# Low weight parts moved from GpSimd to VectorE, and the late adaLN bias folded into the first partial product from preloaded rows

A Trainium2 kernel in raw Bass, reviewed for correctness before it was run.

## The reference

~~~python
import math
import jax
import jax.numpy as jnp
from jax import lax
import numpy as np
D_MODEL = 1024
BATCH = 1
SEQ = 256
DEPTH = 1
HEAD_DIM = D_MODEL // 16
N_FOX_HEADS = 8
N_MOBA_HEADS = 8
FOX_WIDTH = N_FOX_HEADS * HEAD_DIM
MOBA_WIDTH = N_MOBA_HEADS * HEAD_DIM
IN_COLS = 3 * FOX_WIDTH + N_FOX_HEADS + 3 * MOBA_WIDTH + 2 * D_MODEL
Q_BLOCK = 128
MOBA_BLOCK = 256
MOBA_TOPK = 3
MOBA_Q_CHUNK = 32
PEER_HEADS = 8
PEER_N_KEYS = 128
PEER_N_EXPERTS = PEER_N_KEYS * PEER_N_KEYS
PEER_TOPK = 16
PEER_QUERY_DIM = 256
PEER_HALF = PEER_QUERY_DIM // 2
PEER_TOKEN_CHUNK = 128
EPS = 1e-6
NEG = -1e30
kernel_name = "hybrid_fox_moba_peer_adaln_block"
def rms_norm(x, g):
    xf = x.astype(jnp.float32)
    y = xf * lax.rsqrt(jnp.mean(xf * xf, axis=-1, keepdims=True) + EPS)
    return (y * g.astype(jnp.float32)).astype(x.dtype)
def fox_attention(q, k, v, log_f):
    B, H, S, d = q.shape
    F = jnp.cumsum(log_f, axis=-1)
    nq = S // Q_BLOCK
    qb = q.reshape(B, H, nq, Q_BLOCK, d).transpose(2, 0, 1, 3, 4)
    Fq = F.reshape(B, H, nq, Q_BLOCK).transpose(2, 0, 1, 3)
    kpos = jnp.arange(S)
    scale = d ** -0.5
    def block(args):
        qi, Fi, i = args
        s = jnp.einsum('bhqd,bhkd->bhqk', qi, k).astype(jnp.float32) * scale
        s = s + Fi[..., None] - F[:, :, None, :]
        qpos = i * Q_BLOCK + jnp.arange(Q_BLOCK)
        s = jnp.where(kpos[None, :] <= qpos[:, None], s, NEG)
        p = jax.nn.softmax(s, axis=-1).astype(v.dtype)
        return jnp.einsum('bhqk,bhkd->bhqd', p, v)
    out = lax.map(block, (qb, Fq, jnp.arange(nq)))
    return out.transpose(1, 2, 0, 3, 4).reshape(B, H, S, d)
def moba_attention(q, k, v, slopes):
    B, H, S, d = q.shape
    nb = -(-S // MOBA_BLOCK)
    s_pad = nb * MOBA_BLOCK
    pad = ((0, 0), (0, 0), (0, s_pad - S), (0, 0))
    qp, kp, vp = jnp.pad(q, pad), jnp.pad(k, pad), jnp.pad(v, pad)
    kb = kp.reshape(B, H, nb, MOBA_BLOCK, d)
    vb = vp.reshape(B, H, nb, MOBA_BLOCK, d)
    k_mean = jnp.mean(kb.astype(jnp.float32), axis=3)
    n_sel = min(MOBA_TOPK, nb - 1)
    C = MOBA_Q_CHUNK
    nc = s_pad // C
    qc = qp.reshape(B, H, nc, C, d).transpose(2, 0, 1, 3, 4)
    scale = d ** -0.5
    offs = jnp.arange(MOBA_BLOCK)
    b_idx = jnp.arange(B)[:, None, None, None]
    h_idx = jnp.arange(H)[None, :, None, None]
    slope4 = slopes.astype(jnp.float32)[None, :, None, None]
    slope5 = slope4[..., None]
    def chunk(args):
        qi, ci = args
        t0 = ci * C
        bt = t0 // MOBA_BLOCK
        qpos = t0 + jnp.arange(C)
        k_own = lax.dynamic_index_in_dim(kb, bt, axis=2, keepdims=False)
        v_own = lax.dynamic_index_in_dim(vb, bt, axis=2, keepdims=False)
        own_pos = bt * MOBA_BLOCK + offs
        dist_own = (qpos[:, None] - own_pos[None, :]).astype(jnp.float32)
        s_own = jnp.einsum('bhqd,bhkd->bhqk', qi, k_own).astype(jnp.float32) * scale - slope4 * dist_own
        s_own = jnp.where(dist_own >= 0, s_own, NEG)
        if n_sel == 0:
            p = jax.nn.softmax(s_own, axis=-1).astype(v.dtype)
            return jnp.einsum('bhqk,bhkd->bhqd', p, v_own)
        gate = jnp.einsum('bhqd,bhnd->bhqn', qi.astype(jnp.float32), k_mean)
        gate = jnp.where(jnp.arange(nb) < bt, gate, NEG)
        _, sel = lax.top_k(gate, n_sel)
        k_g = kb[b_idx, h_idx, sel]
        v_g = vb[b_idx, h_idx, sel]
        sel_pos = sel[..., None] * MOBA_BLOCK + offs
        dist_sel = (qpos[None, None, :, None, None] - sel_pos).astype(jnp.float32)
        s_sel = jnp.einsum('bhqd,bhqnkd->bhqnk', qi, k_g).astype(jnp.float32) * scale - slope5 * dist_sel
        s_sel = jnp.where((sel < bt)[..., None], s_sel, NEG)
        logits = jnp.concatenate([s_sel.reshape(B, H, C, n_sel * MOBA_BLOCK), s_own], axis=-1)
        p = jax.nn.softmax(logits, axis=-1).astype(v.dtype)
        p_sel = p[..., :n_sel * MOBA_BLOCK].reshape(B, H, C, n_sel, MOBA_BLOCK)
        p_own = p[..., n_sel * MOBA_BLOCK:]
        return (jnp.einsum('bhqnk,bhqnkd->bhqd', p_sel, v_g)
                + jnp.einsum('bhqk,bhkd->bhqd', p_own, v_own))
    out = lax.map(chunk, (qc, jnp.arange(nc)))
    return out.transpose(1, 2, 0, 3, 4).reshape(B, H, s_pad, d)[:, :, :S]
def peer_ffn(h, w_q, sub_keys, u_tab, v_tab):
    B, S, D = h.shape
    T = B * S
    ht = h.reshape(T, D)
    q = (ht @ w_q).reshape(T, PEER_HEADS, 2, PEER_HALF)
    sc = jnp.einsum('thpc,hpnc->thpn', q, sub_keys).astype(jnp.float32)
    s1, i1 = lax.top_k(sc[:, :, 0], PEER_TOPK)
    s2, i2 = lax.top_k(sc[:, :, 1], PEER_TOPK)
    cand = (s1[..., :, None] + s2[..., None, :]).reshape(T, PEER_HEADS, PEER_TOPK * PEER_TOPK)
    cand_id = (i1[..., :, None] * PEER_N_KEYS + i2[..., None, :]).reshape(T, PEER_HEADS, PEER_TOPK * PEER_TOPK)
    top_s, pos = lax.top_k(cand, PEER_TOPK)
    eid = jnp.take_along_axis(cand_id, pos, axis=-1)
    g = jax.nn.softmax(top_s, axis=-1).astype(h.dtype)
    nc = T // PEER_TOKEN_CHUNK
    def chunk(args):
        hc, ec, gc = args
        a = jnp.einsum('cd,chkd->chk', hc, u_tab[ec])
        w = gc * jax.nn.gelu(a)
        return jnp.einsum('chk,chkd->cd', w, v_tab[ec])
    y = lax.map(chunk, (ht.reshape(nc, PEER_TOKEN_CHUNK, D),
                        eid.reshape(nc, PEER_TOKEN_CHUNK, PEER_HEADS, PEER_TOPK),
                        g.reshape(nc, PEER_TOKEN_CHUNK, PEER_HEADS, PEER_TOPK)))
    return y.reshape(B, S, D)
def setup_inputs(seed: int = 0) -> dict:
    key = jax.random.key(seed)
    ks = jax.random.split(key, 20)
    D = D_MODEL
    nrm = lambda k, shape, s: jax.random.normal(k, shape, jnp.float32) * s
    return {
        "x": nrm(ks[0], (BATCH, SEQ, D), 1.0),
        "c": nrm(ks[1], (BATCH, D), 1.0),
        "w_ada": nrm(ks[2], (DEPTH, D, 6 * D), D ** -0.5),
        "b_ada": nrm(ks[3], (DEPTH, 6 * D), 0.02),
        "norm1_g": 1.0 + nrm(ks[4], (DEPTH, D), 0.05),
        "w_in": nrm(ks[5], (DEPTH, D, IN_COLS), D ** -0.5),
        "b_fgate": jnp.linspace(1.0, 4.0, N_FOX_HEADS, dtype=jnp.float32)[None, :] + nrm(ks[6], (DEPTH, N_FOX_HEADS), 0.1),
        "fox_q_g": 1.0 + nrm(ks[7], (DEPTH, HEAD_DIM), 0.05),
        "fox_k_g": 1.0 + nrm(ks[8], (DEPTH, HEAD_DIM), 0.05),
        "moba_q_g": 1.0 + nrm(ks[9], (DEPTH, HEAD_DIM), 0.05),
        "moba_k_g": 1.0 + nrm(ks[10], (DEPTH, HEAD_DIM), 0.05),
        "w_up_fox": nrm(ks[11], (DEPTH, FOX_WIDTH, D), FOX_WIDTH ** -0.5),
        "w_up_moba": nrm(ks[12], (DEPTH, MOBA_WIDTH, D), MOBA_WIDTH ** -0.5),
        "w_out": nrm(ks[13], (DEPTH, D, D), D ** -0.5),
        "norm2_g": 1.0 + nrm(ks[14], (DEPTH, D), 0.05),
        "w_peer_q": nrm(ks[15], (DEPTH, D, PEER_HEADS * PEER_QUERY_DIM), D ** -0.5),
        "peer_sub_keys": nrm(ks[16], (DEPTH, PEER_HEADS, 2, PEER_N_KEYS, PEER_HALF), PEER_HALF ** -0.5),
        "peer_u": nrm(ks[17], (DEPTH, PEER_N_EXPERTS, D), D ** -0.5),
        "peer_v": nrm(ks[18], (DEPTH, PEER_N_EXPERTS, D), (PEER_HEADS * PEER_TOPK) ** -0.5),
    }
def reference(x, c, w_ada, b_ada, norm1_g, w_in, b_fgate, fox_q_g, fox_k_g, moba_q_g, moba_k_g,
              w_up_fox, w_up_moba, w_out, norm2_g, w_peer_q, peer_sub_keys, peer_u, peer_v):
    B, S, D = x.shape
    slopes = 2.0 ** (-8.0 * jnp.arange(1, N_MOBA_HEADS + 1, dtype=jnp.float32) / N_MOBA_HEADS)
    split_at = list(np.cumsum([FOX_WIDTH, FOX_WIDTH, FOX_WIDTH, N_FOX_HEADS,
                               MOBA_WIDTH, MOBA_WIDTH, MOBA_WIDTH, D_MODEL]))
    def heads(t, n_h):
        return t.reshape(B, S, n_h, HEAD_DIM).transpose(0, 2, 1, 3)
    def merge_heads(t):
        return t.transpose(0, 2, 1, 3).reshape(B, S, -1)
    silu_c = jax.nn.silu(c)
    for l in range(DEPTH):
        mod = (silu_c @ w_ada[l] + b_ada[l])[:, None, :]
        shift1, scale1, gate1, shift2, scale2, gate2 = jnp.split(mod, 6, axis=-1)
        h = rms_norm(x, norm1_g[l]) * (1.0 + scale1) + shift1
        z = h @ w_in[l]
        q_a, k_a, v_a, f_a, q_b, k_b, v_b, g_a, g_b = jnp.split(z, split_at, axis=-1)
        q_a = rms_norm(heads(q_a, N_FOX_HEADS), fox_q_g[l])
        k_a = rms_norm(heads(k_a, N_FOX_HEADS), fox_k_g[l])
        log_f = jax.nn.log_sigmoid((f_a + b_fgate[l]).astype(jnp.float32)).transpose(0, 2, 1)
        y_a = merge_heads(fox_attention(q_a, k_a, heads(v_a, N_FOX_HEADS), log_f))
        q_b = rms_norm(heads(q_b, N_MOBA_HEADS), moba_q_g[l])
        k_b = rms_norm(heads(k_b, N_MOBA_HEADS), moba_k_g[l])
        y_b = merge_heads(moba_attention(q_b, k_b, heads(v_b, N_MOBA_HEADS), slopes))
        mixed = jax.nn.sigmoid(g_a) * (y_a @ w_up_fox[l]) + jax.nn.sigmoid(g_b) * (y_b @ w_up_moba[l])
        x = x + gate1 * (mixed @ w_out[l])
        h2 = rms_norm(x, norm2_g[l]) * (1.0 + scale2) + shift2
        x = x + gate2 * peer_ffn(h2, w_peer_q[l], peer_sub_keys[l], peer_u[l], peer_v[l])
    return x
_drawn_inputs = setup_inputs
def setup_inputs(seed=0):
    import zlib
    import numpy as np
    out = dict(_drawn_inputs(seed))
    spreads = {}
    factors = {'b_ada': 3.555,
     'norm1_g': 3.81,
     'fox_q_g': 8.0,
     'fox_k_g': 8.0,
     'moba_q_g': 8.0,
     'moba_k_g': 8.0,
     'norm2_g': 7.963}
    for name, (base, spread) in spreads.items():
        noise = np.random.default_rng([zlib.crc32(name.encode()), seed]).standard_normal(out[name].shape)
        drawn = base * np.exp(spread * noise) if base else spread * noise
        out[name] = jnp.asarray(drawn.astype(out[name].dtype))
    for name, factor in factors.items():
        out[name] = (out[name] * factor).astype(out[name].dtype)
    return out
~~~

## The kernel before

This version passed the check below.

Parts that the change does not touch are left out, as marked.

~~~python
from contextlib import ExitStack
import concourse.bass as bass
from concourse import mybir
F32 = mybir.dt.float32
F32R = mybir.dt.float32r
U32 = mybir.dt.uint32
I32 = mybir.dt.int32
ALU = mybir.AluOpType
ACT = mybir.ActivationFunctionType
AX_X = mybir.AxisListType.X
P = 128
EPS = 1e-6
NEG = -1e30
HD = 64
HEADS = 8
TOPK = 16
LISTS = 2 * HEADS
WIDE = 4
NARROW = 4
NCAND = WIDE * TOPK + (TOPK - WIDE) * NARROW
NW = 4
NL = 2
NLO = 4
NU = 8
NV = 8
ND = 8
DVE_ROWS = (NV, NV + 2, NV + 4)
NB = 6
NS = 4
QA, VA, KA, QB, KB, VB = range(6)
NZ_QKV = 6
STEPS = HEADS + 3
NZ = 10
ADA = 12
ADA_FIRST = 4
ADA_SPLIT = 6
ADA_LATE = {8: 10, 16: 11}
ADA_LATE_FIRST = min(ADA_LATE.values())
PAIRS = TOPK // 2
GROUPS = [[(0, 1), (1, 1), (2, 2), (4, 2), (6, 2)], [(0, 2), (2, 2), (4, 2), (6, 2)]]
SLOT = {"choice": ((None, None, 7, 11, 15), (59, 63, 67, 71)), "attention": 18, "up": 35, "out": 45, "scores": 55}
ATTENTION_SLOTS = 16
# ... lines 43 to 82 left out
def z_order(tiles):
    items = ["f"]
    behind = []
    for c in range(NZ_QKV):
        items += [("z", c, t) for t in range(tiles)]
        items += behind
        behind = [("qkT", c, t) for t in range(tiles)] if c in (QA, KA, QB, KB) else []
        if c == KA:
            items.append("Fcol")
        if c:
            items.append(("ada", ADA_FIRST + c - 1))
    return items + behind + [("ada", ADA_FIRST + NZ_QKV - 1)]
def gate_blocks(u, total):
    return range(u * total // (2 * STEPS), (u + 1) * total // (2 * STEPS))
def block_kernel(nc, x, c, w_ada, b_ada, norm1_g, w_in, b_fgate, fox_q_g, fox_k_g, moba_q_g, moba_k_g,
                 w_up_fox, w_up_moba, w_out, norm2_g, w_peer_q, peer_sub_keys, peer_u, peer_v, out):
    T, D = x.shape[1], x.shape[2]
    TILES = T // P
    KD = D // P
    HALF = D // 2
    NG = TILES * HEADS
    GW = HEADS * HD
    F_AT = 3 * GW
    z_at = [0, 2 * GW, GW] + [F_AT + HEADS + n * GW for n in range(NZ - 3)]
    slopes = [2.0 ** (-8.0 * (h + 1) / HEADS) for h in range(HEADS)]
    plan = psum_plan(TILES)
    assert TILES == 2 and KD == 8 and GW == 512
    chunks = [("ada", n) for n in range(ADA_FIRST)]
    for n in range(ADA - ADA_FIRST):
        chunks += [("z", n), ("ada", ADA_FIRST + n)]
    chunks += [("z", n) for n in range(ADA - ADA_FIRST, NZ)]
    chunks += [("up", 0), ("up", 1), ("out", 0), ("out", 1), ("sk", 0)] + [("peer", n) for n in range(4)]
    chunk_no = {key: n for n, key in enumerate(chunks)}
    late = [("up", c, g) for c in range(2) for g in range(2)]
    late += [("out", n) for n in range(4)] + [("peer", n) for n in range(8)]
    late_no = {key: n for n, key in enumerate(late)}
    with ExitStack() as ctx:
        def sb(name, shape, dt=F32):
            return ctx.enter_context(nc.sbuf_tensor(name, shape, dt))
        def sem(name):
            return ctx.enter_context(nc.semaphore(name))
        ring = sb("ring", [P, NW, KD, 512])
        uv = ring[:].rearrange("p a k n -> p (a k n)").rearrange("p (s d) -> p s d", d=D)
        u_at = (max(n for n, key in enumerate(chunks) if key == ("peer", 0)) % NW) * (8 * 512 // D)
        def u_row(k):
            return uv[:, (u_at + k % NU) % (NU + NV), :]
        def v_row(k):
            return uv[:, (u_at + NU + k % NV) % (NU + NV), :]
        with ExitStack() as first:
            def sb_first(name, shape):
                return first.enter_context(nc.sbuf_tensor(name, shape, F32R))
            hT_hi = sb_first("hT_hi", [P, KD, T])
            hT_lo = sb_first("hT_lo", [P, KD, T])
            w_hi = sb_first("w_hi", [P, KD, 512])
            w_lo = sb_first("w_lo", [P, NLO, 512])
        late_ring = sb("late_ring", [P, NL, 2048])
        sc = sb("sc", [P, LISTS * P])
# ... lines 140 to 147 left out
        h2 = gates[:, 0, :, :].rearrange("p a n -> p (a n)").rearrange("p (t d) -> p t d", t=TILES)
        rows = sb("rows", [P, 4, D])
        score = sb("score", [P, NS, T])
        pT = sb("pT", [P, 2, TILES, P])
# ... lines 152 to 162 left out
        raw = sb("raw", [72, P])
        cols = sb("cols", [P, 72])
        gain = sb("gain", [P, 4])
        group_no = {(t, n): n + t * len(GROUPS[0]) for t in range(TILES) for n in range(len(GROUPS[t]))}
        sums_first = score[:].rearrange("p a n -> p (a n)")[:, 0:D].rearrange("p (a n) -> p a n", a=2)
        sums = wide[:].rearrange("p (a n) -> p a n", a=2)
        silu = sb("silu", [P, KD])
        mod = sb("mod", [P, 16])
        a1 = sb("a1", [P, KD])
# ... lines 172 to 177 left out
        fcol = sb("fcol", [P, TILES, HEADS])
        ident = sb("ident", [P, P])
        ones = sb("ones", [P, P])
        mask = sb("mask", [P, T])
# ... lines 182 to 187 left out
        nrm = sb("nrm", [P, 4, TILES * HEADS])
        mx = sb("mx", [P, 2, HEADS])
        rsum = sb("rsum", [P, 2, HEADS])
        v16 = sb("v16", [P, LISTS, TOPK])
        i16 = sb("i16", [P, LISTS, TOPK], U32)
        tv = sb("tv", [P, HEADS, TOPK])
        pos = sb("pos", [P, HEADS * TOPK], U32)
        gsum = sb("gsum", [P, 2, HEADS])
        g_sb = sb("g_sb", [P, NG * TOPK])
        eid = sb("eid", [P, NG * TOPK], I32)
        idx = sb("idx", [P, 3, TOPK], I32)
        adot = sb("adot", [P, 2, TOPK])
        gel = sb("gel", [P, TOPK])
        ew = sb("ew", [P, 2, TOPK])
        banks = [ctx.enter_context(nc.psum_tensor(f"bank{b}", [P, 512], F32)) for b in range(NB)]
        ps_y = ctx.enter_context(nc.psum_tensor("ps_y", [P, D], F32))
        s_c = sem("c_loaded")
        s_small = sem("small_loaded")
        s_x = sem("x_loaded")
        s_chunk = [sem(f"chunk_landed{n}") for n in range(NW)]
        s_late = [sem(f"late_landed{n}") for n in range(NL)]
        s_misc = sem("gains_and_forget_weights_loaded")
        s_acc = sem("ada_partials_ready")
        s_summed = sem("ada_partials_summed")
        s_a1 = sem("norm1_factors_ready")
        s_gate = sem("gate_product_ready")
        s_gz = sem("gate_logits_ready")
        s_sigmoid = sem("gate_ready")
        s_const = sem("constants_ready")
        s_pool = sem("pool_step")
        s_dve = sem("dve_step")
        s_item = sem("psum_item_ready")
        s_bank = [sem(f"bank_read{b}") for b in range(NB)]
        s_sig = sem("sigmoid_c_ready")
        s_silu = sem("silu_ready")
        s_sq = sem("squares_ready")
        s_var = sem("variance_ready")
        s_root = sem("root_ready")
        s_xn = sem("row_ready_for_transpose")
        s_fneg = sem("minus_abs_f_ready")
        s_fexp = sem("exp_f_ready")
        s_fone = sem("one_plus_exp_ready")
        s_fln = sem("log_ready")
# ... lines 231 to 241 left out
        s_turned_read = sem("q_or_k_in_sbuf")
        s_w_hi = sem("weights_hi_ready")
        s_w_lo = sem("weights_lo_ready")
        s_w_used = sem("weight_block_multiplied")
        s_x1 = sem("x1_ready")
# ... lines 247 to 264 left out
        s_stored = sem("stored")
        turned_no = {key: n for n, key in enumerate(("qkT", a, t) for a in (QA, KA, QB, KB) for t in range(TILES))}
        def bank(key):
            if key in turned_no:
# ... lines 269 to 271 left out
        def await_item(eng, key):
            if key in turned_no:
                eng.wait_ge(s_turned, turned_no[key] + 1)
            else:
                eng.wait_ge(s_item, plan[key] + 1)
        def read(ins, key):
            return ins.then_inc(s_turned_read if key in turned_no else s_bank[plan[key] % NB], 1)
        def await_read(eng, key):
            if key in turned_no:
                eng.wait_ge(s_turned_read, turned_no[key] + 1)
            else:
                eng.wait_ge(s_bank[plan[key] % NB], plan[key] // NB + 1)
        def await_chunk_read(eng, n):
            what, m = chunks[n]
            if what == "ada" and m < ADA_FIRST:
                if m < ADA_FIRST - 1:
                    eng.wait_ge(s_summed, m + 1)
                else:
                    await_item(eng, "ada_cols")
            elif what == "ada":
# ... lines 292 to 298 left out
            elif what == "peer":
                await_item(eng, ("qp", 0, 2 * m + 1))
            else:
                eng.wait_ge(s_w_lo, (m + 1) * KD)
        def await_block(eng, n, k):
            if k < KD - 1:
                eng.wait_ge(s_w_used, n * (KD - 1) + k + 1)
            elif n < NZ_QKV:
                await_item(eng, ("z", n, TILES - 1))
            else:
                eng.wait_ge(s_gate, (n - NZ_QKV + 1) * TILES)
        def gates_done(u):
            return [n // KD * TILES + t for n in gate_blocks(u, 4 * KD) if n % KD == KD - 1 for t in range(TILES)]
        def late_user(no):
            what = late[no]
            return {"up": ("up", 1) + what[1:], "out": ("o", 1) + what[1:], "peer": ("qp", 1) + what[1:]}[what[0]]
        block = ctx.enter_context(nc.Block())
        @block.sync
        def _(sp):
            def late_chunk(no):
                if no >= NL:
                    await_item(sp, late_user(no - NL))
                what = late[no]
                dst = late_ring[:, no % NL, :]
                if what[0] == "up":
                    src = (w_up_fox, w_up_moba)[what[2]][0].rearrange("(k p) n -> p k n", p=P)
                    src = src[:, :, what[1] * 512:(what[1] + 1) * 512]
                    dst = dst.rearrange("p (k n) -> p k n", n=512)
                else:
                    src = (w_out if what[0] == "out" else w_peer_q)[0].rearrange("(k p) n -> p k n", p=P)
                    src = src[:, :, what[1] * 256:(what[1] + 1) * 256]
                    dst = dst.rearrange("p (k n) -> p k n", n=256)
                sp.dma_start(dst, src).then_inc(s_late[no % NL], 16)
            def chunk(n):
                what, m = chunks[n]
                if n >= NW:
                    await_chunk_read(sp, n - NW)
                dst = ring[:, n % NW, :, :]
                if what == "sk":
                    src = peer_sub_keys[0].rearrange("h q n c -> n (h q) c")
                    dst = dst[:, 0:4, :].rearrange("p k (l c) -> p (k l) c", c=P)
                elif what == "up":
                    src = (w_up_fox, w_up_moba)[m][0].rearrange("(k p) n -> p k n", p=P)
                    dst = dst.rearrange("p (k a) n -> p k (a n)", a=2)
                else:
                    w = {"ada": w_ada, "z": w_in, "out": w_out, "peer": w_peer_q}[what]
                    at = z_at[m] if what == "z" else m * 512
                    src = w[0].rearrange("(k p) n -> p k n", p=P)[:, :, at:at + 512]
                sp.dma_start(dst, src).then_inc(s_chunk[n % NW], 16)
            sp.dma_start(raw[0:KD, :], c.rearrange("a (k p) -> (a k) p", p=P)).then_inc(s_c, 16)
            chunk(0)
            for src, at in ((norm1_g, 8), (norm2_g, 16), (b_ada, 24)):
                sp.dma_start(raw[at:at + src.shape[1] // P, :], src.rearrange("a (k p) -> (a k) p", p=P)) \
                  .then_inc(s_small, 16)
            sp.dma_start(x_sb[:], x[0].rearrange("(t p) d -> p t d", p=P)).then_inc(s_x, 16)
            for n in range(1, len(chunks)):
                chunk(n)
            await_block(sp, NZ - 1, KD - 1)
            for no in range(len(late)):
                late_chunk(no)
            for t in range(TILES):
                for h in range(2):
                    cut = slice(h * HALF, (h + 1) * HALF)
                    sp.wait_ge(s_yrow, 2 * t + h + 1)
                    sp.dma_start(out[0, t * P:(t + 1) * P, cut], wide[:, cut]).then_inc(s_stored, 16)
            sp.wait_ge(s_stored, 32 * TILES)
        @block.gpsimd
        def _(pool):
            pool.memset(ones[:], 1.0).then_inc(s_pool, 1)
            pool.memset(ident[:], 0.0).then_inc(s_pool, 1)
            pool.memset(mask[:], 0.0).then_inc(s_pool, 1)
            pool.memset(sel[:], 0.0).then_inc(s_pool, 1)
            pool.iota(dist_i, pattern=[[-1, T]], base=P, channel_multiplier=1).then_inc(s_pool, 1)
            pool.iota(iota_i[:], pattern=[[1, TOPK]], base=0, channel_multiplier=0).then_inc(s_pool, 1)
            pool.wait_ge(s_pool, 6)
            pool.affine_select(out=ident[:], in_=ident[:], compare_op=ALU.not_equal, fill=1.0, base=0,
                               pattern=[[-1, P]], channel_multiplier=1).then_inc(s_const, 1)
            pool.affine_select(out=mask[:], in_=mask[:], compare_op=ALU.is_ge, fill=NEG, base=P,
                               pattern=[[-1, T]], channel_multiplier=1).then_inc(s_const, 1)
            pool.affine_select(out=sel[:], in_=sel[:], compare_op=ALU.not_equal, fill=1.0, base=0,
                               pattern=[[-1, HEADS], [0, P]], channel_multiplier=1).then_inc(s_const, 1)
            pool.tensor_copy(dist[:], dist_i).then_inc(s_pool, 1)
            pool.tensor_copy(iota_f[:], iota_i[:]).then_inc(s_const, 1)
            pool.wait_ge(s_pool, 7)
            pool.affine_select(out=dist[:], in_=dist[:], compare_op=ALU.is_ge, fill=-NEG, base=P,
                               pattern=[[-1, T]], channel_multiplier=1).then_inc(s_const, 1)
            pool.wait_ge(s_misc, 10 * 16)
            pool.tensor_copy(wf_hi[:], wf[:]).then_inc(s_wf, 1)
            pool.wait_ge(s_wf, 1)
            pool.tensor_tensor(wf_lo[:], wf[:], wf_hi[:].bitcast(F32), ALU.subtract).then_inc(s_wf, 1)
            for n in range(NZ):
                no = chunk_no["z", n]
                for k in range(KD):
                    w = ring[:, no % NW, k, :]
                    pool.wait_ge(s_w_hi, n * KD + k + 1)
                    j = n * KD + k
                    if j >= NLO:
                        await_block(pool, (j - NLO) // KD, (j - NLO) % KD)
                    pool.tensor_tensor(w_lo[:, j % NLO, :], w, w_hi[:, k, :].bitcast(F32),
                                       ALU.subtract).then_inc(s_w_lo, 1)
            pool.sem_inc(s_ufree, NU)
            pool.sem_inc(s_vfree, NV)
            def take(i, r):
                pool.wait_ge(s_eid, i + 1)
                pool.sem_inc(s_free, 1)
                pool.tensor_copy(idx[:, r, :], eid[:, bass.ds(i * TOPK, TOPK)]).then_inc(s_idx, 1)
                pool.wait_ge(s_idx, i + 1)
                pool.sem_inc(s_free, 1)
            def fetch_u(i, k, r):
                pool.wait_ge(s_ufree, i * TOPK + k + 1)
                pool.sem_inc(s_free, 1)
                pool.indirect_dma_start(
                    u_row(k), None, peer_u[0],
                    bass.IndirectOffsetOnAxis(ap=idx[:, r, k:k + 1], axis=0)).then_inc(s_u[k % NU], 16)
            def fetch_v(i, k, r):
                pool.wait_ge(s_vfree, i * TOPK + k + 1)
                pool.sem_inc(s_free, 1)
                pool.indirect_dma_start(
                    v_row(k), None, peer_v[0],
                    bass.IndirectOffsetOnAxis(ap=idx[:, r, k:k + 1], axis=0)).then_inc(s_v[k % NV], 16)
            take(0, 0)
            for k in range(TOPK):
                if k < NU and k % 4 == 0:
                    await_chunk_read(pool, chunk_no["peer", k // 4])
                fetch_u(0, k, 0)
            await_chunk_read(pool, chunk_no["peer", 3])
            with pool.Fori(0, (NG - 1) // 3) as n:
                for j in range(3):
# ... lines 427 to 434 left out
        def _(dve):
# ... lines 436 to 441 left out
            squares = [0]
            def inverse_root(n, count):
                v, r, q, m = (nrm[:, j, 0:count] for j in range(4))
                roots[0] += 1
                dve.tensor_scalar(v, ss[:, 0:count], 1.0 / n, EPS, ALU.mult, ALU.add).then_inc(s_var, 1)
                dve.wait_ge(s_root, roots[0])
                link(dve.reciprocal(r, q))
                link(dve.tensor_tensor(m, r, r, ALU.mult))
                link(dve.tensor_tensor(m, m, v, ALU.mult))
                link(dve.tensor_scalar(m, m, -0.5, 1.5, ALU.mult, ALU.add))
                link(dve.tensor_tensor(v, r, m, ALU.mult))
            def partials(first, last):
                for j in range(first, last):
                    n, k = j // KD, j % KD
                    acc = sums[:, n % 2, :]
                    no = chunk_no["ada", n]
                    w = ring[:, no % NW, k, :]
                    if k == 0:
                        dve.wait_ge(s_chunk[no % NW], 16 * (no // NW + 1))
                        if n >= ADA_FIRST + 2:
                            await_item(dve, ("ada", n - 2))
                        link(dve.tensor_scalar(acc, w, silu[:, 0:1], None, ALU.mult))
                        continue
                    link(dve.scalar_tensor_tensor(out=acc, in0=w, scalar=silu[:, k:k + 1], in1=acc,
                                                  op0=ALU.mult, op1=ALU.add))
                    if k == KD - 1:
                        for m in range(4):
                            part = acc[:, m * P:(m + 1) * P]
                            at = 24 + 4 * n + m
                            ins = dve.scalar_tensor_tensor(out=part, in0=ident[:], scalar=cols[:, at:at + 1],
                                                           in1=part, op0=ALU.mult, op1=ALU.add)
                        ins.then_inc(s_acc, 1)
            def partials_first(n):
                acc = sums_first[:, n % 2, :]
                dve.wait_ge(s_chunk[n % NW], 16)
                if n >= 2:
                    dve.wait_ge(s_summed, n - 1)
                ins = dve.tensor_scalar(acc, ring[:, n, 0, :], silu[:, 0:1], None, ALU.mult)
                for k in range(1, ADA_SPLIT):
                    link(ins)
                    ins = dve.scalar_tensor_tensor(out=acc, in0=ring[:, n, k, :], scalar=silu[:, k:k + 1],
                                                   in1=acc, op0=ALU.mult, op1=ALU.add)
                ins.then_inc(s_acc, 1)
            await_item(dve, "c")
            read(dve.tensor_copy(cols[:, 0:KD], bank("c")[:, 0:KD]), "c")
            await_read(dve, "c")
            dve.wait_ge(s_sig, 1)
            dve.tensor_tensor(silu[:], silu[:], cols[:, 0:KD], ALU.mult).then_inc(s_silu, 1)
            dve.wait_ge(s_silu, 1)
            partials_first(0)
            await_item(dve, "cols")
            read(dve.tensor_copy(cols[:, KD:72], bank("cols")[:, KD:72]), "cols")
            await_read(dve, "cols")
            for t in range(TILES):
                dve.wait_ge(s_sq, t + 1)
                inverse_root(D, 1)
                if t:
                    await_item(dve, ("xT", t - 1, 1))
                dve.tensor_scalar(wide[:], x_sb[:, t, :], nrm[:, 0, 0:1], None, ALU.mult).then_inc(s_xn, 1)
                dve.wait_ge(s_xn, t + 1)
            for n in range(1, ADA_FIRST):
                partials_first(n)
            await_item(dve, "ada_cols")
            b = bank("ada_cols")
            link(dve.tensor_tensor(mod[:], b[:, 0:4 * ADA_FIRST], cols[:, 24:24 + 4 * ADA_FIRST], ALU.add))
            read(dve.tensor_tensor(mod[:], mod[:], b[:, 4 * ADA_FIRST:8 * ADA_FIRST], ALU.add), "ada_cols")
            await_read(dve, "ada_cols")
            dve.scalar_tensor_tensor(out=a1[:], in0=mod[:, 8:16], scalar=1.0, in1=cols[:, 8:16],
                                     op0=ALU.add, op1=ALU.mult).then_inc(s_a1, 1)
            dve.wait_ge(s_a1, 1)
            for n in range(KD // 2):
                for k in (2 * n, 2 * n + 1):
# ... lines 514 to 516 left out
                    if k % 4 == 3:
                        read(ins, key)
                    else:
                        ins.then_inc(s_h, 1)
            for n in range(KD // 2):
                cut = slice(2 * n, 2 * n + 2)
                dve.wait_ge(s_h_hi, n + 1)
                dve.tensor_tensor(hT_lo[:, cut, :], hT[:, cut, :], hT_hi[:, cut, :].bitcast(F32),
                                  ALU.subtract).then_inc(s_h_lo, 1)
            dve.wait_ge(s_misc, 10 * 16)
            for n in (0, 2):
                link(dve.tensor_scalar(gain[:, n:n + 1], gain[:, n:n + 1], HD ** -0.5, None, ALU.mult))
            xs, a, b, neg = (fx[:, n, :] for n in range(4))
            def forget_logits():
                await_item(dve, "f")
                read(dve.tensor_scalar(xs, bank("f")[0:HEADS, 0:T], bf[:, 0:1], None, ALU.add), "f")
                await_read(dve, "f")
                link(dve.scalar_tensor_tensor(out=a, in0=xs, scalar=-1.0, in1=xs, op0=ALU.mult, op1=ALU.min))
                dve.tensor_scalar(xs, xs, 0.0, None, ALU.min).then_inc(s_fneg, 1)
                dve.wait_ge(s_fneg, 1)
            def forget_gates():
                dve.wait_ge(s_fexp, 1)
                dve.tensor_scalar(b, b, 1.0, None, ALU.add).then_inc(s_fone, 1)
                dve.wait_ge(s_fln, 1)
                link(dve.tensor_tensor(xs, xs, a, ALU.subtract))
                link(dve.memset(b, 1.0))
                link(dve.tensor_tensor_scan(a, b, xs, 0.0, ALU.mult, ALU.add))
                dve.tensor_scalar(neg, a, -1.0, None, ALU.mult).then_inc(s_F, 1)
            partials(ADA_FIRST * KD, (ADA_FIRST + 1) * KD)
            forget_logits()
            norms = 0
            for c_ in range(NZ_QKV):
                if c_:
                    n = ADA_FIRST + c_
                    partials(n * KD, (n + 1) * KD)
                if c_ == QB:
                    await_item(dve, "Fcol")
                    dve.tensor_copy(fcol[:].rearrange("p t h -> p (t h)"),
                                    bank("Fcol")[:, 0:TILES * HEADS]).then_inc(s_bank[plan["Fcol"] % NB], 1)
                if c_ not in (QA, KA, QB, KB):
                    continue
                for t in range(TILES):
                    dve.wait_ge(s_sq, TILES + norms + t + 1)
                    link(dve.tensor_reduce(ss[:, t * HEADS:(t + 1) * HEADS],
                                           tmp[:, t, :].rearrange("p (h d) -> p h d", d=HD), AX_X, ALU.add))
                inverse_root(HD, TILES * HEADS)
                for t in range(TILES):
                    key = ("z", c_, t)
                    if norms >= 2:
                        pc, pt = [(a, b) for a in (QA, KA, QB, KB) for b in range(TILES)][norms - 2]
                        await_item(dve, ("qkT", pc, pt))
                    ins = dve.tensor_tensor(
                        qn[:, norms % 2, :].rearrange("p (h d) -> p h d", d=HD),
                        bank(key)[:].rearrange("p (h d) -> p h d", d=HD),
                        nrm[:, 0, t * HEADS:(t + 1) * HEADS].unsqueeze(2).to_broadcast([P, HEADS, HD]), ALU.mult)
                    read(ins, key)
                    norms += 1
                if c_ == QA:
                    forget_gates()
            def between(u):
                first = ADA_LATE_FIRST * KD + u
                partials(first, min(first + 1, ADA * KD))
            def norm2_scale():
                for n in (8, 9):
                    await_read(dve, ("ada", n))
                for h in range(2):
                    key = ("g2", h)
                    await_item(dve, key)
                    cut = slice(h * HALF, (h + 1) * HALF)
                    read(dve.scalar_tensor_tensor(out=rows[:, 1, cut], in0=rows[:, 1, cut], scalar=1.0,
                                                  in1=bank(key)[:], op0=ALU.add, op1=ALU.mult), key)
                    await_read(dve, key)
            def attention(t, g, steps_=range(STEPS)):
                nk = (t + 1) * P
                n0 = (t * 2 + g) * HEADS
                par = g
                for s in steps_:
                    if s < HEADS:
                        key = ("S", t, g, s)
                        sl = score[:, s % NS, 0:nk]
                        await_item(dve, key)
                        if n0 + s >= NS:
                            o = n0 + s - NS
                            await_item(dve, ("PT", o // (2 * HEADS), o // HEADS % 2, o % HEADS))
                        if g == 0:
                            ins = dve.scalar_tensor_tensor(out=sl, in0=bank(key)[:, 0:nk], scalar=fcol[:, t, s:s + 1],
                                                           in1=mask[:, T - nk:T], op0=ALU.add, op1=ALU.add)
                        else:
                            ins = dve.scalar_tensor_tensor(out=sl, in0=dist[:, T - nk:T], scalar=-slopes[s],
                                                           in1=bank(key)[:, 0:nk], op0=ALU.mult, op1=ALU.add)
                        read(ins, key)
                        await_read(dve, key)
                        link(dve.tensor_reduce(mx[:, par, s:s + 1], sl, AX_X, ALU.max))
                        dve.tensor_scalar(mx[:, par, s:s + 1], mx[:, par, s:s + 1], -1.0, None,
                                          ALU.mult).then_inc(s_sc_max, 1)
                    if 1 <= s <= HEADS:
# ... lines 613 to 615 left out
                        po = score[:, o % NS, 0:nk]
                        dve.tensor_scalar(po, po, rsum[:, par, o:o + 1], None, ALU.mult).then_inc(s_prob, 1)
                    if t == 0:
                        between(g * STEPS + s)
# ... lines 620 to 629 left out
            def out_part(t, q):
                key = ("o", t, q)
                cut = slice(q * 256, (q + 1) * 256)
                await_item(dve, key)
                read(dve.tensor_tensor(tmp[:, q % 2, 0:256], bank(key)[:, 0:256], rows[:, 0, cut], ALU.mult), key)
                await_read(dve, key)
                dve.tensor_tensor(x_sb[:, t, cut], x_sb[:, t, cut], tmp[:, q % 2, 0:256],
                                  ALU.add).then_inc(s_x1, 1)
                dve.wait_ge(s_x1, t * 4 + q + 1)
                dve.tensor_tensor_reduce(tmp[:, q % 2, 256:512], x_sb[:, t, cut], x_sb[:, t, cut], 1.0, 0.0,
                                         ALU.mult, ALU.add, sq4[:, q:q + 1]).then_inc(s_sq4, 1)
                link(dve.tensor_tensor(h2[:, t, cut], x_sb[:, t, cut], rows[:, 1, cut], ALU.mult))
                dve.wait_ge(s_sq4, t * 4 + q + 1)
            def norm2(t):
                link(dve.tensor_reduce(ss[:, 0:1], sq4[:], AX_X, ALU.add))
                inverse_root(D, 1)
                for h in range(2):
                    cut = slice(h * HALF, (h + 1) * HALF)
                    dve.scalar_tensor_tensor(out=h2[:, t, cut], in0=h2[:, t, cut], scalar=nrm[:, 0, 0:1],
                                             in1=rows[:, 2, cut], op0=ALU.mult, op1=ALU.add).then_inc(s_h2, 1)
                dve.wait_ge(s_h2, 2 * t + 2)
            def top16(values, indices, scores, n):
# ... lines 652 to 683 left out
            def choose_experts(t, n):
# ... lines 685 to 687 left out
                tp = tv[:, 0:nh, :]
                at = t * P + h * TOPK
                gt = g_sb[:, at:at + nk].rearrange("p (h k) -> p h k", k=TOPK)
                dve.tensor_tensor(gt, tp, tp[:, :, 0:1].to_broadcast([P, nh, TOPK]),
                                  ALU.subtract).then_inc(s_g0, 1)
                lo, hi, l2, h2_ = (pw[:, n, 0:nk] for n in range(4))
                af, bf_, m, d = (pf[:, n, 0:nk] for n in range(4))
                ps = pos[:, 0:nk]
                link(dve.tensor_scalar(hi, ps, 4, None, ALU.logical_shift_right))
                link(dve.tensor_scalar(lo, ps, TOPK - 1, None, ALU.bitwise_and))
                link(dve.tensor_scalar(h2_, ps, 2, None, ALU.logical_shift_right))
                link(dve.tensor_scalar(l2, ps, NARROW - 1, None, ALU.bitwise_and))
                link(dve.tensor_scalar(m, ps, float(WIDE * TOPK), None, ALU.is_ge))
# ... lines 701 to 734 left out
            def run(slot):
                for stage in behind.get(slot, ()):
                    stage()
            def dots(i, par, t, slot=None):
                for k in range(TOPK):
                    dve.wait_ge(s_u[k % NU], i * (16 * (TOPK // NU)) + 16 * (k // NU + 1))
# ... lines 741 to 773 left out
            def finish(t):
                if t:
                    dve.wait_ge(s_stored, 32 * t)
                for h in range(2):
# ... lines 778 to 782 left out
                    cut = slice(h * HALF, (h + 1) * HALF)
                    dve.tensor_tensor(wide[:, cut], ps_y[:, cut], rows[:, 3, cut], ALU.mult).then_inc(s_ytaken, 1)
                    dve.wait_ge(s_ytaken, 2 * t + h + 1)
                    dve.tensor_tensor(wide[:, cut], wide[:, cut], x_sb[:, t, cut], ALU.add).then_inc(s_yrow, 1)
# ... lines 787 to 811 left out
        def _(act):
# ... lines 813 to 817 left out
            await_read(act, "c")
            act.activation(silu[:], cols[:, 0:KD], ACT.Sigmoid).then_inc(s_sig, 1)
            for n, src in enumerate((fox_q_g, fox_k_g, moba_q_g, moba_k_g)):
                for h in range(2):
# ... lines 822 to 833 left out
            for n in range(KD // 2):
# ... lines 835 to 847 left out
                act.activation(hT_hi[:, cut, :], hT[:, cut, :], ACT.Copy).then_inc(s_h_hi, 1)
            def round_weights(first, last):
                for j in range(first, last):
                    n, k = j // KD, j % KD
                    no = chunk_no["z", n]
                    if k == 0:
                        act.wait_ge(s_chunk[no % NW], 16 * (no // NW + 1))
                    if n:
                        await_block(act, n - 1, k)
                    act.activation(w_hi[:, k, :], ring[:, no % NW, k, :], ACT.Copy).then_inc(s_w_hi, 1)
            round_weights(0, KD)
            def forget_logs():
# ... lines 860 to 920 left out
            def norm2_diagonals():
                for k in range(KD):
                    act.activation(diag[:, k, :], ident[:], ACT.Copy, scale=cols[:, 16 + k:17 + k]).then_inc(s_dg, 1)
            def keys_out():
                for n in range(4):
# ... lines 926 to 993 left out
            def diagonal(i, par, k):
                act.wait_ge(s_vfree, i * TOPK + (k + 1 - ND + NV))
                act.activation(diag[:, k % ND, :], ident[:], ACT.Copy,
                               scale=ew[:, par, k:k + 1]).then_inc(s_diag, 1)
            def diagonals(i, par, slot=None):
                act.wait_ge(s_ew, i + 1)
                for k in range(TOPK):
# ... lines 1001 to 1043 left out
        def _(pe):
# ... lines 1045 to 1051 left out
            def chunk(key):
                n = chunk_no[key]
                pe.wait_ge(s_chunk[n % NW], 16 * (n // NW + 1))
                return ring[:, n % NW, :, :]
            def turn(key, srcs):
# ... lines 1057 to 1094 left out
            def z_block(n, k, places, ready):
                lo = w_lo[:, (n * KD + k) % NLO, :]
                pe.wait_ge(s_w_lo, n * KD + k + 1)
                for t, place in enumerate(places):
                    at = slice(t * P, (t + 1) * P)
# ... lines 1100 to 1200 left out
            def late_chunk(t, what, m, g=0):
# ... lines 1202 to 1206 left out
                no = late_no[(what, m, g) if what == "up" else (what, m)]
                pe.wait_ge(s_late[no % NL], 16 * (no // NL + 1))
                return late_ring[:, no % NL, :].rearrange("p (k n) -> p k n", n=512 if what == "up" else 256)
            def turn_wide(t, h):
# ... lines 1211 to 1260 left out
            for m in range(8):
                behind.setdefault(SLOT["scores"] + 2 * m, []).append(lambda m=m: queries(1, m))
            def add_rows(i, first, last, slot=None):
                ks = [k for k in range(TOPK) if not (isinstance(i, int) and i == NG - 1 and k in DVE_ROWS)]
                for n, k in enumerate(ks):
# ... lines 1266 to 1298 left out
_INS = ["x", "c", "w_ada", "b_ada", "norm1_g", "w_in", "b_fgate", "fox_q_g", "fox_k_g", "moba_q_g", "moba_k_g",
        "w_up_fox", "w_up_moba", "w_out", "norm2_g", "w_peer_q", "peer_sub_keys", "peer_u", "peer_v"]
def kernel(**inputs):
# ... lines 1302 to 1306 left out
    for name in _INS:
        a = np.ascontiguousarray(inputs[name])
        arrays[f"in_{name}"] = a
        args.append(nc.dram_tensor(f"in_{name}", a.shape, mybir.dt.from_np(a.dtype), kind="ExternalInput").ap())
    out = nc.dram_tensor("out_y", inputs["x"].shape, F32, kind="ExternalOutput").ap()
# ... lines 1312 to 1315 left out
~~~

## The change

The change takes the 80 `w_lo` subtractions off GpSimd and runs them on VectorE through `low_parts`. They are interleaved with the adaLN partial sums and, for the gate weights, with the attention steps. To make room on VectorE, the four diagonal bias adds per late adaLN chunk are dropped. `rows` is zeroed, the bias is loaded into its partition 0, and the first product of each chunk becomes a fused multiply-add with that row as addend, so the later sum over partitions adds the bias once.

~~~diff
--- before.py
+++ after.py
@@ -205,8 +205,10 @@
         s_small = sem("small_loaded")
         s_x = sem("x_loaded")
         s_chunk = [sem(f"chunk_landed{n}") for n in range(NW)]
         s_late = [sem(f"late_landed{n}") for n in range(NL)]
+        s_zero = sem("rows_zeroed")
+        s_bias = sem("ada_bias_rows_loaded")
         s_misc = sem("gains_and_forget_weights_loaded")
         s_acc = sem("ada_partials_ready")
         s_summed = sem("ada_partials_summed")
         s_a1 = sem("norm1_factors_ready")
@@ -350,8 +352,11 @@
             for src, at in ((norm1_g, 8), (norm2_g, 16), (b_ada, 24)):
                 sp.dma_start(raw[at:at + src.shape[1] // P, :], src.rearrange("a (k p) -> (a k) p", p=P)) \
                   .then_inc(s_small, 16)
             sp.dma_start(x_sb[:], x[0].rearrange("(t p) d -> p t d", p=P)).then_inc(s_x, 16)
+            sp.wait_ge(s_zero, 1)
+            for r, at in enumerate((2, 4, 3, 5)):
+                sp.dma_start(rows[0:1, r, :], b_ada[0:1, at * D:(at + 1) * D]).then_inc(s_bias, 16)
             for n in range(1, len(chunks)):
                 chunk(n)
             await_block(sp, NZ - 1, KD - 1)
             for no in range(len(late)):
@@ -363,8 +368,9 @@
                     sp.dma_start(out[0, t * P:(t + 1) * P, cut], wide[:, cut]).then_inc(s_stored, 16)
             sp.wait_ge(s_stored, 32 * TILES)
         @block.gpsimd
         def _(pool):
+            pool.memset(rows[:], 0.0).then_inc(s_zero, 1)
             pool.memset(ones[:], 1.0).then_inc(s_pool, 1)
             pool.memset(ident[:], 0.0).then_inc(s_pool, 1)
             pool.memset(mask[:], 0.0).then_inc(s_pool, 1)
             pool.memset(sel[:], 0.0).then_inc(s_pool, 1)
@@ -385,18 +391,8 @@
             pool.wait_ge(s_misc, 10 * 16)
             pool.tensor_copy(wf_hi[:], wf[:]).then_inc(s_wf, 1)
             pool.wait_ge(s_wf, 1)
             pool.tensor_tensor(wf_lo[:], wf[:], wf_hi[:].bitcast(F32), ALU.subtract).then_inc(s_wf, 1)
-            for n in range(NZ):
-                no = chunk_no["z", n]
-                for k in range(KD):
-                    w = ring[:, no % NW, k, :]
-                    pool.wait_ge(s_w_hi, n * KD + k + 1)
-                    j = n * KD + k
-                    if j >= NLO:
-                        await_block(pool, (j - NLO) // KD, (j - NLO) % KD)
-                    pool.tensor_tensor(w_lo[:, j % NLO, :], w, w_hi[:, k, :].bitcast(F32),
-                                       ALU.subtract).then_inc(s_w_lo, 1)
             pool.sem_inc(s_ufree, NU)
             pool.sem_inc(s_vfree, NV)
             def take(i, r):
                 pool.wait_ge(s_eid, i + 1)
@@ -459,19 +455,28 @@
                     if k == 0:
                         dve.wait_ge(s_chunk[no % NW], 16 * (no // NW + 1))
                         if n >= ADA_FIRST + 2:
                             await_item(dve, ("ada", n - 2))
-                        link(dve.tensor_scalar(acc, w, silu[:, 0:1], None, ALU.mult))
+                        r, h = (n - ADA_FIRST) // 2, n % 2
+                        bias = rows[:, (0, 2, 1, 3)[r], h * HALF:(h + 1) * HALF]
+                        link(dve.scalar_tensor_tensor(out=acc, in0=w, scalar=silu[:, 0:1], in1=bias,
+                                                      op0=ALU.mult, op1=ALU.add))
                         continue
-                    link(dve.scalar_tensor_tensor(out=acc, in0=w, scalar=silu[:, k:k + 1], in1=acc,
-                                                  op0=ALU.mult, op1=ALU.add))
-                    if k == KD - 1:
-                        for m in range(4):
-                            part = acc[:, m * P:(m + 1) * P]
-                            at = 24 + 4 * n + m
-                            ins = dve.scalar_tensor_tensor(out=part, in0=ident[:], scalar=cols[:, at:at + 1],
-                                                           in1=part, op0=ALU.mult, op1=ALU.add)
+                    ins = dve.scalar_tensor_tensor(out=acc, in0=w, scalar=silu[:, k:k + 1], in1=acc,
+                                                   op0=ALU.mult, op1=ALU.add)
+                    if k < KD - 1:
+                        link(ins)
+                    else:
                         ins.then_inc(s_acc, 1)
+            def low_parts(first, last):
+                for j in range(first, last):
+                    n, k = j // KD, j % KD
+                    dve.wait_ge(s_w_hi, j + 1)
+                    if j >= NLO:
+                        await_block(dve, (j - NLO) // KD, (j - NLO) % KD)
+                    w = ring[:, chunk_no["z", n] % NW, k, :]
+                    dve.tensor_tensor(w_lo[:, j % NLO, :], w, w_hi[:, k, :].bitcast(F32),
+                                      ALU.subtract).then_inc(s_w_lo, 1)
             def partials_first(n):
                 acc = sums_first[:, n % 2, :]
                 dve.wait_ge(s_chunk[n % NW], 16)
                 if n >= 2:
@@ -541,15 +546,17 @@
                 link(dve.tensor_tensor(xs, xs, a, ALU.subtract))
                 link(dve.memset(b, 1.0))
                 link(dve.tensor_tensor_scan(a, b, xs, 0.0, ALU.mult, ALU.add))
                 dve.tensor_scalar(neg, a, -1.0, None, ALU.mult).then_inc(s_F, 1)
-            partials(ADA_FIRST * KD, (ADA_FIRST + 1) * KD)
+            low_parts(0, NLO)
             forget_logits()
             norms = 0
             for c_ in range(NZ_QKV):
-                if c_:
-                    n = ADA_FIRST + c_
-                    partials(n * KD, (n + 1) * KD)
+                for k in range(KD):
+                    j = c_ * KD + NLO + k
+                    low_parts(j, j + 1)
+                    j = (ADA_FIRST + c_) * KD + k
+                    partials(j, j + 1)
                 if c_ == QB:
                     await_item(dve, "Fcol")
                     dve.tensor_copy(fcol[:].rearrange("p t h -> p (t h)"),
                                     bank("Fcol")[:, 0:TILES * HEADS]).then_inc(s_bank[plan["Fcol"] % NB], 1)
@@ -575,8 +582,11 @@
                     forget_gates()
             def between(u):
                 first = ADA_LATE_FIRST * KD + u
                 partials(first, min(first + 1, ADA * KD))
+                for n in (gate_blocks(u - 1, 4 * KD) if u else ()):
+                    j = NZ_QKV * KD + NLO + n
+                    low_parts(j, min(j + 1, NZ * KD))
             def norm2_scale():
                 for n in (8, 9):
                     await_read(dve, ("ada", n))
                 for h in range(2):
~~~

## The check

The check is the build for the chip, then a run in the instruction-level simulator with its race detector on. The run must end, and the outputs must be finite and agree with the reference within bounds. The ways it can end:

A. it passes
B. a data race: two accesses to the same memory (SBUF, PSUM or DRAM) that nothing orders, a PSUM bank conflict among them
C. a semaphore race: a wait that different increments can meet, or an increment or clear that is not ordered with a wait and can change what the wait sees
D. deadlock or hang: instructions wait on each other for ever, whether the build finds the cycle, the simulator stops, or the run times out
E. NaN or inf turns up in an output or on the way
F. wrong values: finite, but they differ from the reference by more than the check allows
G. a read of memory that was never written or still holds another tile's data, or an access out of bounds
H. the build refuses the kernel: no space, an operand or instruction that the hardware rules do not allow, or a check of the builder such as low-precision accumulation
I. the chip stops the program with an error

## The review, before the run

**Bias rows (highest risk).** `rows` gains two early writers and one early reader.
- GpSimd runs `pool.memset(rows[:], 0.0).then_inc(s_zero, 1)`.
- SP runs `sp.wait_ge(s_zero, 1)`, then issues four DMAs into `rows[0:1, r, :]`, each with `.then_inc(s_bias, 16)`. `s_bias` therefore ends at 64.
- VectorE reads `bias = rows[:, (0, 2, 1, 3)[r], h * HALF:(h + 1) * HALF]` at `k == 0` of each late chunk, n = 4..11.

Memset to DMA is ordered by `s_zero`. Memset to the VectorE read is ordered too: SP issues chunks 1 and up after that wait, and VectorE waits for `s_chunk`.

DMA to the VectorE read is the problem. The change declares `s_bias` and increments it, but adds no wait on it. The semaphore is new, so no unchanged code can wait on it either. Before the read, `partials` waits only for `s_chunk[no % NW]` and, from n = 6, for `("ada", n - 2)`.

For n = 4 the chunk number is 5, so the wait is `s_chunk[1] >= 32`. That proves chunks 1 and 5 landed. It says nothing about the four bias transfers, which are separate DMAs with their own semaphore. Issue from the same SP queue does not help: the Trainium skill's "DMA: Bandwidth & Descriptors" says completion is not FIFO per issuing engine and that the completion semaphore is the ordering available.

In time, the bias probably lands long before chunk 5, so the values would probably be right. A happens-before check should still report the partition-0 write against the read. The later evacuation into `rows` inherits the same missing edge.

**Bias mapping.** DMA order (2, 4, 3, 5) gives rows 0..3 = gate1, scale2, shift2, gate2. For n = 4,5 / 6,7 / 8,9 / 10,11 the read picks rows 0 / 2 / 1 / 3, with h = n % 2. This is consistent. Partitions 1..127 hold zero, so the sum over partitions adds the bias once. The result overwrites a half-row only after `s_acc`, which follows its read.

**`low_parts` coverage.** The prologue gives j = 0..3. The six `c_` trips give 4..51. `between` gives 52 + n for `gate_blocks(u - 1, 32)`, u = 1..21, so n = 0..29. `min(j + 1, NZ * KD)` makes j = 80 and 81 empty. All 80 increments of `s_w_lo` occur once and in order.

**`w_lo` reuse.** Slot j % 4 is rewritten only after `await_block` for j - 4. `w_hi` is overwritten only after PE used the block, which needed `s_w_lo` and hence VectorE's read. The ring slot is reloaded only after `s_w_lo >= (m + 1) * KD`.

**Deadlock.** At trip `c_`, VectorE now needs `w_hi` of the next block, k = 0..3, before it norms `c_`. ScalarE must therefore round those before it waits for that norm's variance. That order is not visible, but rounding ahead is what keeps PE fed.

For the chunk chain, z2 (chunk 8) needs `s_w_lo >= 8`, reached at `c_ = 0`, k = 3. z6 (chunk 16) needs 40, reached at `c_ = 4`, k = 3. During the gates, PE at step u needs at most three blocks beyond what VectorE's step u - 1 guarantees without its lookahead, and the lookahead is four.

**Sums and semaphores.** `acc` for n + 2 still waits for `("ada", n)`, and `s_acc` still rises once per chunk. GpSimd's `s_pool >= 6` still counts four memsets and two iotas, because the new memset uses `s_zero`. The earlier `s_ufree` and `s_vfree` credits do not release gathers early, since `take` waits for `s_eid`.

**Build and numerics.** Operands start at partition 0, the shapes match, and the subtraction is unchanged in dtype. Hidden aliases of `rows` remain a small unknown.

The place that deserves the least trust is the `bias` read in `partials`, with nothing waiting for `s_bias`.

Chances: A 11%, B 73%, C 1%, D 9%, E 1%, F 2%, G 1%, H 1%, I 1%.

Forecast: B.

## The result

The version failed with a semaphore race.

~~~text
SemaphoreRace: The program ends on core 0 but no engine of the core is ordered after these semaphore increments. Wait for each on core 0 before the program ends (a plain Pool drain also waits for Pool's own DMAs):
  semaphore $110 ada_bias_rows_loaded: SP (I-59) (incremented it to 16), SP (I-60) (incremented it to 32), SP (I-61) (incremented it to 48), SP (I-62) (incremented it to 64)
~~~

## The repair

A later version passed the same check. Against the failing version:

~~~diff
--- before.py
+++ after.py
@@ -542,18 +542,19 @@
             def forget_gates():
                 dve.wait_ge(s_fexp, 1)
                 dve.tensor_scalar(b, b, 1.0, None, ALU.add).then_inc(s_fone, 1)
                 dve.wait_ge(s_fln, 1)
                 link(dve.tensor_tensor(xs, xs, a, ALU.subtract))
                 link(dve.memset(b, 1.0))
                 link(dve.tensor_tensor_scan(a, b, xs, 0.0, ALU.mult, ALU.add))
                 dve.tensor_scalar(neg, a, -1.0, None, ALU.mult).then_inc(s_F, 1)
             low_parts(0, NLO)
+            dve.wait_ge(s_bias, 4 * 16)
             forget_logits()
             norms = 0
             for c_ in range(NZ_QKV):
                 for k in range(KD):
                     j = c_ * KD + NLO + k
                     low_parts(j, j + 1)
                     j = (ADA_FIRST + c_) * KD + k
                     partials(j, j + 1)
                 if c_ == QB:
~~~

## Why

**The fault.** The change declares a new semaphore, `s_bias = sem("ada_bias_rows_loaded")`, and SP increments it in this loop:

`for r, at in enumerate((2, 4, 3, 5)):`
`sp.dma_start(rows[0:1, r, :], b_ada[0:1, at * D:(at + 1) * D]).then_inc(s_bias, 16)`

The loop makes four trips and each transfer adds 16, so the semaphore goes 16, 32, 48, 64. No other line increments it. The message lists exactly four SP instructions, I-59 to I-62, with those four values.

Nothing waits for it. The name is new, and the change adds only the declaration and the increment, so no unchanged line can use it. The other new semaphore, `s_zero`, is incremented by the GpSimd memset and awaited by `sp.wait_ge(s_zero, 1)`, and the tool does not name it.

**How the message comes about.** The simulator reaches the end of the program and looks for an engine that is ordered after each increment of `s_bias`. It finds none, and no engine waits for that semaphore, so it reports a semaphore race: DMA increments that no engine of the core is ordered after when the program ends.

**The read that depended on it.** VectorE uses the bias rows at `k == 0` of each late chunk, as `in1=bias`. For n = 4 the chunk number is 5, so the load wait that `partials` makes before that read is `s_chunk[1] >= 32`. That wait counts chunks 1 and 5, not the bias transfers.

The printed message nevertheless names no data race on `rows`, although the run got to the end of the program, past those reads. One possible reason is that the later chunk load covers the earlier bias loads. The Trainium skill's "DMA: Bandwidth & Descriptors" says that a completion increment lands only after every earlier write from its DMA engine. Chunk 5 is issued on SP after the bias rows and spans 128 partitions, hence all 16 engines. Whether the race detector reasons this way, or would have reported a data race after the semaphore one, is not settled.

**The repair.** The whole repair is one line on VectorE:

`dve.wait_ge(s_bias, 4 * 16)`

It removes the message because 4 * 16 = 64 is the full total: the wait passes only after all four increments, so VectorE is ordered after each of them. A smaller multiple of 16 would leave some increment without an engine after it.

It is also a real cure rather than a way to quiet the check. It stands after `low_parts(0, NLO)` and before `forget_logits()`, and so before the first call of `partials` in the `c_` loop. The bias rows are therefore known to have landed before VectorE first reads them, without relying on how the chunk loads complete. A wait on the same total at the end of SP's program should remove the message too, but it would leave the reads without a direct edge (not run).

The `low_parts` move, the zeroing of `rows` and the mapping of bias pieces to rows are unchanged between the failing and the passing version, so they do not fail this check by themselves.

## On a chip

Probably no wrong bias: by the Trainium skill's "DMA: Bandwidth & Descriptors", each completion increment of chunk 5 lands after the earlier writes of its DMA engine, and chunk 5 uses all 16, though the same page tells authors to rely on the transfer's own completion semaphore instead. Whether increments that nothing awaits do harm at the end of a program on a chip is not shown here.

## The review in hindsight

The review named the cause and chose another letter. It worked out that "`s_bias` therefore ends at 64" and that the change "adds no wait on it", then used this only as a missing edge for the `bias` read and the later evacuation into `rows`, and gave C 1%.

The step that went wrong is "A happens-before check should still report the partition-0 write against the read." It rested on "completion is not FIFO per issuing engine". The same passage of that page gives the reason: a later transfer on few engines says nothing about an earlier one on more. Chunk 5 is the opposite case, a 128-partition load on all 16 engines issued after the bias loads, so the data race was less certain than stated.

The other half was the semaphore itself. In this kernel a total of 64 from four DMA increments against zero waits meant that no engine of the core was ordered after them when the program ended, and that is reported as a semaphore race. The kernel's own tail, `sp.wait_ge(s_stored, 32 * TILES)`, awaits even its last stores before the program ends, and nothing did the same for `s_bias`.

The checks on coverage, slot reuse and bias mapping agree with the repaired run, which passed with those parts unchanged.

## What to carry to other kernels

When a change adds a semaphore, list its increments and its waits: a final value that no engine waits for failed this check at program end, with no data race in the printed message. Put the wait on the engine that reads the data, before its first read, and for several transfers in flight together on one semaphore wait for the full total. Before calling a missing wait on a DMA a data race, see whether a later awaited transfer from the same queue covers all the engines of the earlier one. A DMA's increment that no engine of the core is ordered after when the program ends is a fault to report either way, and in this kernel such a covering transfer did not replace a wait on the DMA's own semaphore.
